# A change to a kernel

A Trainium2 kernel in Tile. Each change is traced through the code before it is run; then its result is given, and at the end why.

## The inputs

From the reference program:

~~~python
D_MODEL = 1024
BATCH = 1
SEQ = 1024
DEPTH = 1
DEC_BATCH = 8
DEC_SEQ = 1
PAST_LEN = 8192
PAGE_SIZE = 128
D_MIX = D_MODEL
N_MIXERS = 4
GROUP_W = D_MIX // N_MIXERS
HEADS_PER_MIXER = 4
HEAD_DIM = GROUP_W // HEADS_PER_MIXER
IN_WIDTH = 8 * GROUP_W
CONV_A_WIDTH = 31
CONV_D_WIDTH = 3
POOL_WINDOWS = (2, 4, 8, 16)
POOL_BUF = max(POOL_WINDOWS) - 1
CHUNK = 128
D_FF = -(-8 * D_MODEL // (3 * 256)) * 256
N_MOD = 6
RMS_EPS = 1e-6
LN_EPS = 1e-5
kernel_name = 'hymba_conv_pool_gmlp_shortconv_decoder'
_first_inputs = setup_inputs
_narrow_inputs = setup_inputs
~~~

The reference program's inputs, by name, type and shape:

~~~text
x_prompt: float32 [1, 1024, 1024]
x_sample: float32 [8, 1, 1024]
c_prompt: float32 [1, 1024]
c_sample: float32 [8, 1024]
state_conv_a: float32 [1, 8, 30, 256]
state_pool_b: float32 [1, 8, 15, 256]
state_conv_d: float32 [1, 8, 2, 256]
w_ada: float32 [1, 1024, 6144]
b_ada: float32 [1, 6144]
g_pre_mix: float32 [1, 1024]
g_post_mix: float32 [1, 1024]
w_in: float32 [1, 1024, 2048]
conv_a_w: float32 [1, 31, 256]
conv_a_b: float32 [1, 256]
ln_a_g: float32 [1, 256]
ln_a_b: float32 [1, 256]
pool_w: float32 [1, 4, 64, 64]
pool_scale: float32 [1, 256]
ln_c_g: float32 [1, 256]
ln_c_b: float32 [1, 256]
sgu_w: float32 [1, 4, 128, 128]
sgu_b: float32 [1, 4, 128]
conv_d_w: float32 [1, 3, 256]
w_out: float32 [1, 1024, 1024]
g_pre_ffn: float32 [1, 1024]
g_post_ffn: float32 [1, 1024]
w_gate: float32 [1, 1024, 2816]
w_up: float32 [1, 1024, 2816]
w_down: float32 [1, 2816, 1024]
~~~

## The kernel

This version passes the check below. Parts that the changes do not touch are left out, as marked.

~~~python
import numpy as np
import concourse.bacc as bacc
import concourse.bass as bass
import concourse.tile as tile
from concourse import mybir
from concourse.bass_utils import run_bass_kernel_spmd
F32 = mybir.dt.float32
F32R = mybir.dt.float32r
I32 = mybir.dt.int32
AF = mybir.ActivationFunctionType
ALU = mybir.AluOpType
P = 128
D = 1024
KD = 8
SEQ = 1024
ND = 8
T = SEQ + ND
GW = 256
DFF = 2816
W = 344
NC = 3
NT = DFF // P
KH = NT // 2
CW = (256, 256, 260, 260)
CO = (0, 256, 512, 772)
CP = (256, 256, 260, 252)
CM = 260
G0 = 512
ORDER_GU = ("P1", "P6", "P5", "P7", "P2", "P3", "P4")
ORDER_DN = ("P1", "P6", "P7", "P4", "P5", "P3", "P2")
NP = 3
RMS_EPS = 1e-6
LN_EPS = 1e-5
VB, VGPRE, VGPOST, VGFFN, VGPF = 0, 48, 56, 64, 72
VCAW, VCAB, VLAG, VLAB, VPS, VCDW, VINVW, VEPS, VW00, VB0 = 80, 142, 144, 146, 148, 150, 156, 158, 159, 161
NV = 163
IN_ORDER = [2, 0, 3, 1]
def build(nc, tc, a, o, dr):
    from contextlib import ExitStack
    ctx = ExitStack()
    with ctx:
        const = ctx.enter_context(tc.tile_pool(name="const", bufs=1))
        big = ctx.enter_context(tc.tile_pool(name="big", bufs=1))
        sm = ctx.enter_context(tc.tile_pool(name="sm", bufs=2))
        pp = ctx.enter_context(tc.tile_pool(name="pp", bufs=8, space=bass.MemoryType.PSUM))
        def psum():
            return pp.tile([P, 512], F32, tag="ps", name="ps")
        tagof, keep, rings = {}, [], {}
        def bt(shape, dt, tag, name):
            t = big.tile(shape, dt, tag=tag, name=name)
            tagof[id(t)] = tag
            keep.append(t)
            return t
        def ring(nm, n=3):
            i = rings.get(nm, 0)
            rings[nm] = (i + 1) % n
            return f"{nm}{i}"
        free = []
        wrs = ["wr0", "wr1", "wr2"]
        def slot(shape, name, dt=F32):
            return bt(shape, dt, free.pop(0), name)
        def drop(*tiles):
            for t in tiles:
                free.append(tagof.pop(id(t)))
        def load(shape, src, name, tag=None):
            t = const.tile(shape, F32, name=name, tag=tag or name)
            nc.sync.dma_start(out=t, in_=src)
            return t
        sides = []
        def step():
            for g in list(sides):
                if next(g, "end") == "end":
                    sides.remove(g)
        def drain(g):
            if g in sides:
                sides.remove(g)
            for _ in g:
                pass
        def put(dst, src, n=2):
            def g():
                for _ in range(n):
                    yield
                nc.sync.dma_start(out=dst, in_=src)
            sides.append(g())
        cs = sm.tile([P, KD, 32], F32, tag="tmp", name="cs", bufs=4)
        nc.sync.dma_start(out=cs, in_=a["c"])
        xk = [big.tile([P, T], F32, tag=f"y{k}", name=f"x{k}") for k in range(KD)]
        def x_load(part):
            for k in range(KD):
                if part == 0:
                    nc.sync.dma_start(out=xk[k][:, 0:2 * W], in_=a["xa"][k])
                else:
                    nc.sync.dma_start(out=xk[k][:, 2 * W:T], in_=a["xb"][k])
        x_load(0)
        vec = load([P, NV], a["vec"], "vec")
        ident = load([P, P], a["ident"], "ident")
        ones = const.tile([P, P], F32, name="ones")
        nc.vector.memset(ones, 1.0)
        def v(i, n=1):
            return vec[:, i:i + n]
        def fetch(src, kt, n):
            raw = bt([P, kt, n], F32, wrs.pop(0), "wr")
            nc.sync.dma_start(out=raw, in_=src)
            return raw
        def split(raw, kt, n, hi=None, lo=None, lo_eng=None):
            if hi is None:
                hi = bt([P, kt, n], F32R, ring("wh"), "wh")
                lo = bt([P, kt, n], F32R, ring("wl"), "wl")
            nc.scalar.copy(out=hi, in_=raw)
            (lo_eng or nc.gpsimd).tensor_tensor(out=lo, in0=raw, in1=hi.bitcast(F32), op=ALU.subtract)
            wrs.append(tagof.pop(id(raw)))
            return hi, lo
        stream = []
        inflight = []
        ready = []
        def add_weights(src, kt=KD, n=P, tags=None, lo_eng=None):
            stream.append((src, kt, n, tags, lo_eng))
        def w_fetch():
            if stream:
                e = stream.pop(0)
                inflight.append((fetch(*e[:3]), e))
        def w_split():
            if not inflight:
                w_fetch()
            raw, (src, kt, n, tags, lo_eng) = inflight.pop(0)
            hi = lo = None
            if tags is not None:
                hi = bt([P, kt, n], F32R, tags[0], "whx")
                lo = bt([P, kt, n], F32R, tags[1], "wlx")
            ready.append(split(raw, kt, n, hi, lo, lo_eng))
        def w_next():
            if inflight or stream:
                w_split()
            w_fetch()
        def w_take():
            if not ready:
                w_next()
            return ready.pop(0)
        def mm3(out, w, x, start, stop, more=False):
            (wh, wl), (xh, xl) = w, x
            nc.tensor.matmul(out, wh, xh, start=start, stop=False, skip_group_check=more)
            nc.tensor.matmul(out, wh, xl, start=False, stop=False, skip_group_check=more)
            nc.tensor.matmul(out, wl, xh, start=False, stop=stop, skip_group_check=more)
        def cols(c):
            return slice(W * c, W * c + W)
        def npc(c):
            return W if c < 2 else W - ND
        DS = slice(W - ND, W)
        sig = sm.tile([P, KD, 32], F32, tag="tmp", name="csig", bufs=4)
        nc.scalar.activation(out=sig, in_=cs, func=AF.Sigmoid)
        csil = const.tile([P, KD, 32], F32, tag="q3", name="csil")
        nc.vector.tensor_tensor(out=csil, in0=cs, in1=sig, op=ALU.mult)
        mod = const.tile([P, 12, 4, 9], F32, name="mod")
        gmul = {}
        for nm in ("g1", "gt1", "g2", "gt2"):
            gmul[nm] = const.tile([P, KD, 9], F32, name=nm)
        def ada_fetch(s, q, start=False):
            if start:
                t = big.tile([P, 2, 4, P], F32, tag=("y8", "y9", "y11", "y13")[q] if s % 2 else f"t{q}", name="adas")
            else:
                t = bt([P, 2, 4, P], F32, wrs.pop(0), "wr")
            nc.sync.dma_start(out=t, in_=a["wada"][s, q])
            return t
        def ada_mm(acc, q, piece):
            for kk in range(2):
                k = 2 * q + kk
                for g in range(4):
                    nc.tensor.matmul(acc[32 * g:32 * g + 32, :P], csil[:, k, :], piece[:, kk, g, :], start=(k == 0), stop=(k == KD - 1))
        def ada_evac(acc, eng):
            st = sm.tile([P, P], F32, tag="ada", name="ada", bufs=1)
            (eng.copy if eng is nc.scalar else eng.tensor_copy)(out=st, in_=acc[:, :P])
            return st
        def ada_turn(st):
            tp = psum()
            nc.tensor.transpose(tp[:, :P], st, ident)
            return tp
        def ada_finish(s, st, tp=None):
            tp = tp or ada_turn(st)
            tv = tp[:, :P].rearrange("p (g r) -> p g r", g=4)[:, :, 0:9]
            nc.vector.tensor_tensor(out=mod[:, s], in0=tv, in1=v(VB + 4 * s, 4)[:, :, None].to_broadcast([P, 4, 9]), op=ALU.add)
            if s < 4:
                t0 = 2 * s
                nc.vector.scalar_tensor_tensor(out=gmul["g1"][:, t0:t0 + 2], in0=mod[:, s, 2:4], scalar=1.0,
                                               in1=v(VGPRE + t0, 2)[:, :, None].to_broadcast([P, 2, 9]), op0=ALU.add, op1=ALU.mult)
            else:
                t = s - 4
                nc.gpsimd.tensor_scalar(out=gmul["gt1"][:, t], in0=mod[:, s, 0], scalar1=v(VGPOST + t), scalar2=None, op0=ALU.mult)
                nc.gpsimd.tensor_scalar(out=gmul["g2"][:, t], in0=mod[:, s, 2], scalar1=1.0, scalar2=v(VGFFN + t),
                                        op0=ALU.add, op1=ALU.mult)
                nc.gpsimd.tensor_scalar(out=gmul["gt2"][:, t], in0=mod[:, s, 3], scalar1=v(VGPF + t), scalar2=None, op0=ALU.mult)
        def ada_rest():
            cur = ada_fetch(4, 0)
            st = None
            for s in range(4, 12):
                for q in range(4):
                    yield
                    if q == 0:
                        acc = psum()
                    ada_mm(acc, q, cur)
                    wrs.append(tagof.pop(id(cur)))
                    if (s, q) != (11, 3):
                        cur = ada_fetch(s + (q + 1) // 4, (q + 1) % 4)
                    if q == 0 and st is not None:
                        ada_finish(s - 1, st)
                st = ada_evac(acc, nc.scalar)
            yield
            ada_finish(11, st)
        def sh1(k):
            return mod[:, k // 2, k % 2]
        def sh2(k):
            return mod[:, 4 + k, 1]
        def newton(vv, y, t, p, out):
            nc.vector.tensor_scalar(out=t.bitcast(I32), in0=vv.bitcast(I32), scalar1=1, scalar2=None, op0=ALU.logical_shift_right)
            nc.vector.tensor_scalar(out=y.bitcast(I32), in0=t.bitcast(I32), scalar1=-1.0, scalar2=float(0x5F3759DF),
                                    op0=ALU.mult, op1=ALU.add)
            nc.vector.tensor_tensor(out=t, in0=y, in1=y, op=ALU.mult)
            nc.vector.tensor_tensor(out=t, in0=vv, in1=t, op=ALU.mult)
            nc.vector.tensor_scalar(out=p, in0=t, scalar1=0.375, scalar2=-1.25, op0=ALU.mult, op1=ALU.add)
            nc.vector.tensor_tensor(out=t, in0=p, in1=t, op=ALU.mult)
            nc.vector.scalar_tensor_tensor(out=y, in0=t, scalar=1.875, in1=y, op0=ALU.add, op1=ALU.mult)
            newton_step(vv, y, t, out)
        def newton_step(vv, y, t, out):
            nc.vector.tensor_tensor(out=t, in0=y, in1=y, op=ALU.mult)
            nc.vector.scalar_tensor_tensor(out=t, in0=vv, scalar=-0.5, in1=t, op0=ALU.mult, op1=ALU.mult)
            nc.vector.scalar_tensor_tensor(out=out, in0=t, scalar=1.5, in1=y, op0=ALU.add, op1=ALU.mult)
        def small_rsqrt(src, n, out, scale, eps):
            m = src.shape[0]
            vv = sm.tile([P, 9], F32, tag="nv", name="nv")[:m, :n]
            y = sm.tile([P, 9], F32, tag="ny", name="ny")[:m, :n]
            t = sm.tile([P, 9], F32, tag="nt", name="nt")[:m, :n]
            p = sm.tile([P, 9], F32, tag="np", name="np")[:m, :n]
            nc.vector.tensor_scalar(out=vv, in0=src, scalar1=scale, scalar2=eps, op0=ALU.mult, op1=ALU.add)
            newton(vv, y, t, p, out)
        def wide_r(S, tag, W=W, root=True):
            ps = psum()
            nc.tensor.matmul(ps[:, :W], ones, S, start=True, stop=True)
            y = sm.tile([P, W], F32, tag="nw1", name="nw1", bufs=1)
            t = sm.tile([P, W], F32, tag="nw2", name="nw2", bufs=1)
            r = vv = const.tile([P, W], F32, tag=tag, name="r")
# ... lines 240 to 244 left out
            else:
                p = sm.tile([P, W], F32, tag="tmp", name="nw3", bufs=4)[:, :W]
# ... lines 247 to 249 left out
        def compact_r(S, n, out):
            nb = -(-n // P)
            offs = [min(P * b, n - P) for b in range(nb)]
            m9 = sm.tile([P, 9], F32, tag="ns", name="ns")
            for b0 in range(0, nb, 4):
                ps = psum()
                bs = range(b0, min(b0 + 4, nb))
                for b in bs:
# ... lines 258 to 260 left out
            r9 = sm.tile([P, 9], F32, tag="nr", name="nr")
            small_rsqrt(m9[:, :nb], nb, r9[:, :nb], 1.0 / D, RMS_EPS)
            yield
            for b0 in range(0, nb, 4):
                ps = psum()
                w0 = 0
                for b in range(b0, min(b0 + 4, nb)):
                    dg = sm.tile([P, P], F32, tag="dg", name="dg")
# ... lines 269 to 275 left out
        def w0_fetch(q):
            w0[q] = fetch(a["w_first"][q], 2, 4 * P)
        def w0_split(q, lo_eng=None):
            hi = lo = None
            if q == 3:
                hi = big.tile([P, 2, 4 * P], F32R, tag="y14", name="w0h")
                lo = big.tile([P, 2, 4 * P], F32R, tag="y15", name="w0l")
            w0[q] = split(w0[q], 2, 4 * P, hi, lo, lo_eng=lo_eng)
        def first_w(j):
            return lambda k: tuple(t[:, k % 2, P * j:P * j + P] for t in w0[k // 2])
        for j, n in enumerate(IN_ORDER):
            w_in[n] = first_w(j)
        def tile_w(w):
            return lambda k: (w[0][:, k], w[1][:, k])
        rx = big.tile([P, 2 * W], F32, tag="y12", name="rx")
        Sx = big.tile([P, 2 * W], F32, tag="y10", name="Sx")
        def x_stat(S, cl, sq_tile, eng):
            for k in range(KD):
                if k == 0:
                    nc.scalar.activation(out=S, in_=xk[k][:, cl], func=AF.Square)
                else:
                    sq = sq_tile(k)
                    nc.scalar.activation(out=sq, in_=xk[k][:, cl], func=AF.Square)
                    eng.tensor_tensor(out=S, in0=S, in1=sq, op=ALU.add)
        def rx_out(dst):
            return lambda ps, t0, n: nc.scalar.copy(out=dst[:, t0:t0 + n], in_=ps[:, :n])
        st_pieces = {}
        def next_slice(s):
            w0_fetch(s)
            for q in range(4):
                st_pieces[s, q] = ada_fetch(s, q, True)
        next_slice(0)
        x_stat(Sx, slice(0, 2 * W), lambda k: big.tile([P, 2 * W], F32, tag=f"y{13 if k % 2 else 11}", name="sqx"), nc.vector)
        comp = compact_r(Sx, 2 * W, rx_out(rx))
        next(comp)
        hh = [big.tile([P, T], F32R, tag=f"h{k}", name=f"hh{k}") for k in range(KD)]
        hl = [big.tile([P, T], F32R, tag=f"h{8 + k}", name=f"hl{k}") for k in range(KD)]
        yt = {}
        def modulate(src, G, S, r, hi, lo, k, c):
            for _ in modulate_steps(src, G, S, r, hi, lo, k, c):
                pass
        def modulate_steps(src, G, S, r, hi, lo, k, c):
            n0 = npc(c)
            tmp = sm.tile([P, W], F32, tag="tmp", name="tmp", bufs=4)
            nc.vector.scalar_tensor_tensor(out=tmp[:, :n0], in0=src[:, :n0], scalar=G[:, k, 0:1], in1=r[:, :n0],
                                           op0=ALU.mult, op1=ALU.mult)
            yield
            nc.scalar.activation(out=hi[:, :n0], in_=tmp[:, :n0], func=AF.Identity, bias=S(k)[:, 0:1])
            nc.vector.scalar_tensor_tensor(out=lo[:, :n0], in0=tmp[:, :n0], scalar=S(k)[:, 0:1], in1=hi[:, :n0].bitcast(F32),
                                           op0=ALU.add, op1=ALU.subtract)
            if c == 2:
                td = sm.tile([P, ND], F32, tag="td", name="td", bufs=2)
                nc.gpsimd.tensor_tensor(out=td, in0=src[:, DS], in1=G[:, k, 1:9], op=ALU.mult)
                nc.gpsimd.tensor_tensor(out=td, in0=td, in1=r[:, DS], op=ALU.mult)
                nc.gpsimd.tensor_tensor(out=td, in0=td, in1=S(k)[:, 1:9], op=ALU.add)
                nc.gpsimd.tensor_copy(out=hi[:, DS], in_=td)
                nc.gpsimd.tensor_tensor(out=lo[:, DS], in0=td, in1=hi[:, DS].bitcast(F32), op=ALU.subtract)
        for j in range(2):
            add_weights(a["w_v"][j], 4, GW, tags=(f"y{8 + 2 * j}", f"y{9 + 2 * j}"))
        for n in (6, 7, 4, 5, 12, 14, 13, 15, 10, 11):
            add_weights(a["w_in"][n])
        for n in range(KD):
            add_weights(a["w_out"][n], tags=(f"h{2 * n - 2}", f"h{2 * n - 1}") if n > 1 else None, lo_eng=nc.gpsimd if n % 2 else nc.vector)
        accs = [(IN_ORDER[j], 0) for j in range(4)] + [(IN_ORDER[j], 1) for j in range(3)]
        first = {}
        def hx(k, c):
            return hh[k][:, cols(c)], hl[k][:, cols(c)]
        def h_tiles(k2, c):
            gs = [h_tile(k, c) for k in k2]
            for g in gs:
                next(g)
            for g in gs:
                next(g, None)
        def h_tile(k, c):
            return modulate_steps(xk[k][:, cols(c)], gmul["g1"], sh1, rx[:, cols(c)] if c < 2 else rx2, hh[k][:, cols(c)], hl[k][:, cols(c)], k, c)
        def ks(s):
            return 2 * s, 2 * s + 1
        acc = psum()
        for q in range(4):
            ada_mm(acc, q, st_pieces.pop((0, q)))
        w0_split(0)
        st = ada_evac(acc, nc.scalar)
        next_slice(1)
        next(comp)
        next_slice(2)
        tp = ada_turn(st)
        next(comp, None)
        ada_finish(0, st, tp)
        for c in range(2):
            h_tiles(ks(0), c)
        for key in accs:
            first[key] = psum()
        for s in range(4):
            for j, (n, c) in enumerate(accs):
                for k in ks(s):
                    mm3(first[n, c][:, :W], w_in[n](k), hx(k, c), k == 0, k == KD - 1)
                if s == 2 and j == 5:
                    Sx2 = sm.tile([P, W], F32, tag="nw1", name="Sx2", bufs=1)
                    x_stat(Sx2, slice(2 * W, T), lambda k: sm.tile([P, W], F32, tag="tmp", name="sqx", bufs=4), nc.vector)
                    rx2 = const.tile([P, W], F32, tag="p3", name="rx2")
                    comp = compact_r(Sx2, W, rx_out(rx2))
                    w_split()
                    w_split()
                if s < 3:
                    if j == 0:
                        w0_split(s + 1)
                        acc = psum()
                    for q in ((0, 1, 2, 3), (0, 1, 2), (0, 1, 2))[s] if j == 1 else (3,) if j == 3 and s else ():
                        ada_mm(acc, q, st_pieces.pop((s + 1, q)))
                    if j == (3 if s else 1):
                        st = ada_evac(acc, nc.scalar)
                    if j == (4 if s else 2):
                        ada_finish(s + 1, st)
                        for cc in range(2):
                            h_tiles(ks(s + 1), cc)
                        if s == 0:
                            next_slice(3)
                            w_fetch()
                            x_load(1)
                        if s == 1:
                            w_fetch()
        sgut = load([P, 4, P], a["sgut"], "sgut", "p0")
        sgub = load([P, 2, P], a["sgub"], "sgub", "q0")
        lnc = load([P, 2, GW], a["lnc"], "lnc", "p2")
        lncg, lncb = lnc[:, 0], lnc[:, 1]
        poolw = load([P, 2, P], a["poolw"], "poolw", "q1")
        icnt = load([P, 2, 16], a["icnt"], "icnt")
        sta = load([P, 2, ND, 31], a["sta"], "sta", "p1")
        stb = load([P, 2, ND, 16], a["stb"], "stb", "q2")
        std = load([P, 2, ND, 3], a["std"], "std")
        nc.gpsimd.affine_select(out=sgut, in_=sgut, pattern=[[0, 4], [1, P]], compare_op=ALU.is_ge, fill=0.0, base=0,
                                channel_multiplier=-1)
        def ytiles(k, th, tl):
            yt[k] = (bt([P, 2, G0], F32R, th, f"ya{k}"), bt([P, 2, T - G0], F32R, tl, f"yb{k}"))
        def y_parts(k, t0, t1):
            for g, (b0, b1) in enumerate(((0, G0), (G0, T))):
                s0, s1 = max(t0, b0), min(t1, b1)
                if s0 < s1:
                    yield yt[k][g][:, 0, s0 - b0:s1 - b0], yt[k][g][:, 1, s0 - b0:s1 - b0], slice(s0 - t0, s1 - t0)
        def y_split(k, src, tk, lo_eng=None):
            for hi, lo, s in y_parts(k, tk.start, tk.stop):
                nc.scalar.copy(out=hi, in_=src[:, s])
                (lo_eng or nc.vector).tensor_tensor(out=lo, in0=src[:, s], in1=hi.bitcast(F32), op=ALU.subtract)
        za, ca = {}, {}
        state = {}
        sg = {}
        def a_start(i):
            za[i] = big.tile([P, 30 + SEQ], F32, tag=f"y{12 + i}", name=f"za{i}")
            nc.gpsimd.memset(za[i][:, 0:30], 0.0)
            sg[i] = big.tile([P, T], F32, tag=f"t{i}", name="sg")
        def gate(i):
            def fn(ps, c):
                nc.scalar.activation(out=sg[i][:, cols(c)], in_=ps[:, :W], func=AF.Sigmoid)
            return fn
        def value(i):
            def fn(ps, c):
                n0 = npc(c)
                nc.vector.tensor_tensor(out=za[i][:, 30 + W * c:30 + W * c + n0], in0=ps[:, :n0], in1=sg[i][:, W * c:W * c + n0], op=ALU.mult)
                if c == 2:
                    nc.vector.tensor_tensor(out=sta[:, i, :, 30], in0=ps[:, DS], in1=sg[i][:, SEQ:T], op=ALU.mult)
            return fn
        def conv_a(per):
            for i in range(2):
                acc = ca[i] = big.tile([P, T], F32, tag=f"y{14 + i}", name=f"ca{i}")
                nc.vector.tensor_scalar(out=acc[:, :SEQ], in0=za[i][:, 0:SEQ], scalar1=v(VCAW + 31 * i), scalar2=v(VCAB + i),
                                        op0=ALU.mult, op1=ALU.add)
                for j in range(1, 31):
                    nc.vector.scalar_tensor_tensor(out=acc[:, :SEQ], in0=za[i][:, j:j + SEQ], scalar=v(VCAW + 31 * i + j),
                                                   in1=acc[:, :SEQ], op0=ALU.mult, op1=ALU.add)
                    if (j - 1) % per[i] == per[i] - 1:
                        yield
                nc.sync.dma_start(out=o["nap"][:, i], in_=za[i][:, SEQ:SEQ + 30])
            nc.sync.dma_start(out=o["nas"], in_=sta[:, :, :, 1:31])
            for i in range(2):
                t = sm.tile([P, ND, 31], F32, tag="nrm", name="cad", bufs=4)
                nc.gpsimd.tensor_tensor(out=t, in0=sta[:, i], in1=v(VCAW + 31 * i, 31)[:, None, :].to_broadcast([P, ND, 31]), op=ALU.mult)
                nc.vector.tensor_reduce(out=ca[i][:, SEQ:T], in_=t, axis=mybir.AxisListType.X, op=ALU.add)
                nc.vector.tensor_scalar(out=ca[i][:, SEQ:T], in0=ca[i][:, SEQ:T], scalar1=v(VCAB + i), scalar2=None, op0=ALU.add)
            yield
            for i in range(2):
                ytiles(i, f"y{12 + i}", f"t{4 + i}")
            nrm = ln_a((0, 1, 2, 3))
            yield from pause(3)
            ln_a_back((0, 1, 2, 3), nrm)
            state["a0"] = True
            yield
            nrm = ln_a((4, 5, 6, 7))
            yield from pause(3)
            ln_a_back((4, 5, 6, 7), nrm)
            yield
            nrm = ln_a((8,))
            yield from pause(5)
            ln_a_back((8,), nrm)
        def pause(n):
            for _ in range(n):
                yield
        def ln_a(grp):
            ng = len(grp)
            m = P if grp[0] < 8 else ND
            mv = sm.tile([P, 4, 2], F32, tag="mv", name="mv")
            rs = sm.tile([P, 4], F32, tag="rs", name="rs")
            pss = []
            for j, b in enumerate(grp):
                if j % 2 == 0:
                    ps = psum()
                o0 = GW * (j % 2)
                pss.append(ps[:, o0:o0 + GW])
                for i in range(2):
                    nc.tensor.transpose(ps[:m, o0 + P * i:o0 + P * i + P], ca[i][:, P * b:P * b + m], ident)
            for j, b in enumerate(grp):
                st = sm.tile([P, 6], F32, tag="bst", name="bst")
                nc.vector.bn_stats(out=st[:m], in_=pss[j][:m])
                nc.vector.bn_aggr(out=mv[:m, j], in_=st[:m])
            small_rsqrt(mv[:m, :ng, 1], ng, rs[:m, :ng], 1.0, LN_EPS)
            nrm = []
            for j, b in enumerate(grp):
                nr = sm.tile([P, GW], F32, tag="nrm", name="nrm", bufs=4)
                nrm.append(nr)
                nc.vector.tensor_scalar(out=nr[:m], in0=pss[j][:m], scalar1=mv[:m, j, 0:1], scalar2=rs[:m, j:j + 1],
                                        op0=ALU.subtract, op1=ALU.mult)
            return nrm
        def ln_a_back(grp, nrm):
            m = P if grp[0] < 8 else ND
            t0 = P * grp[0]
            nn = m * len(grp)
            tk = slice(t0, t0 + nn)
            for i in range(2):
                ps = psum()
                for j, b in enumerate(grp):
                    nc.tensor.transpose(ps[:, P * j:P * j + m], nrm[j][:m, P * i:P * i + P], ident[:m, :m])
                nc.scalar.activation(out=ca[i][:, tk], in_=ps[:, :nn], func=AF.Silu, scale=v(VLAG + i), bias=v(VLAB + i))
                y_split(i, ca[i][:, tk], tk, nc.gpsimd if grp[0] == 8 or i else nc.vector)
        vn, cu = {}, {}
        vds = {}
        def c_start():
            for j in range(2):
                vn[j] = big.tile([P, 4, GW], F32, tag=f"t{2 + j}", name=f"vn{j}")
        def v_units(wv):
            for grp in ((0, 1, 2, 3), (4,), (5, 6, 7), (8,)):
                ng = len(grp)
                m = P if grp[0] < 8 else ND
                mv = sm.tile([P, 4, 2], F32, tag="mv", name="mv")
                rs = sm.tile([P, 4], F32, tag="rs", name="rs")
                pss = []
                for j, b in enumerate(grp):
                    ps = psum()
                    pss.append(ps)
                    for k in range(KD):
# ... lines 524 to 528 left out
                    st = sm.tile([P, 6], F32, tag="bst", name="bst")
# ... lines 530 to 533 left out
                for j, b in enumerate(grp):
                    if b == 8:
                        vds[0] = sm.tile([P, GW], F32, tag="nrm", name="vd", bufs=4)[:ND]
# ... lines 537 to 540 left out
        def uu(i):
            def fn(ps, c):
                if c == 0:
                    cu[i] = big.tile([P, T], F32, tag=f"t{i}", name=f"cu{i}")
                nc.scalar.copy(out=cu[i][:, cols(c)], in_=ps[:, :W])
            return fn
        def sgu(i):
            ytiles(4 + i, f"y{8 + 2 * i}", f"y{9 + 2 * i}")
            for hb in range(2):
                ps = psum()
                for hd in range(2):
                    for b in range(4):
# ... lines 553 to 555 left out
                t = const.tile([P, 4, P], F32, tag="p3", name="sgt")
# ... lines 557 to 559 left out
                if hb == 1:
                    ps = psum()
                    nc.tensor.transpose(ps[:, :ND], vds[0][:, P * i:P * i + P], ident[:ND, :ND])
                    td = sm.tile([P, ND], F32, tag="td", name="td", bufs=2)
                    nc.vector.tensor_scalar(out=td, in0=ps[:, :ND], scalar1=v(VW00 + i), scalar2=v(VB0 + i), op0=ALU.mult, op1=ALU.add)
                    nc.vector.tensor_tensor(out=cu[i][:, SEQ:T], in0=cu[i][:, SEQ:T], in1=td, op=ALU.mult)
                yield
                y_split(4 + i, cu[i][:, 512 * hb:], slice(512 * hb, T), nc.gpsimd) if hb else y_split(4 + i, cu[i][:, :512], slice(0, 512), nc.gpsimd)
        zb = {}
        def bb(i):
            def fn(ps, c):
                if c == 0:
                    zb[i] = big.tile([P, 16 + SEQ], F32, tag="y3" if i else "y0", name="z")
                    nc.vector.memset(zb[i][:, 0:16], 0.0)
                n0 = npc(c)
                nc.scalar.copy(out=zb[i][:, 16 + W * c:16 + W * c + n0], in_=ps[:, :n0])
                if c == 2:
                    nc.scalar.copy(out=stb[:, i, :, 15], in_=ps[:, DS])
            return fn
        def pool(i):
            z = zb[i]
            put(o["nbp"][:, i], z[:, SEQ + 1:SEQ + 16], 1)
            sa = big.tile([P, 16 + SEQ], F32, tag="y1", name="sa")
            sb = big.tile([P, 16 + SEQ], F32, tag="t0" if i else "y2", name="sb")
            n = SEQ + 16
            hp = slice(64, P)
            nc.gpsimd.tensor_tensor(out=sa[:, 1:n], in0=z[:, 1:n], in1=z[:, 0:n - 1], op=ALU.add)
# ... lines 587 to 597 left out
            sd = sm.tile([P, ND], F32, tag="td", name="td", bufs=2)
# ... lines 599 to 601 left out
            t16 = sm.tile([P, 16], F32, tag="t16", name="t16")
# ... lines 603 to 607 left out
            ytiles(2 + i, f"y{4 + 2 * i}", f"y{5 + 2 * i}")
            for src, t0, nn in ((sb[:, 16:528], 0, 512), (sb[:, 528:n], 512, 512), (sd, SEQ, ND)):
                ps = psum()
                nc.tensor.matmul(ps[:, :nn], poolw[:, i], src, start=True, stop=True)
                for hi, lo, s in y_parts(2 + i, t0, t0 + nn):
# ... lines 613 to 618 left out
        def dc(i):
            def fn(ps, c):
                if c == 0:
                    zd[i] = big.tile([P, 2 + SEQ], F32, tag="t3" if i else "t1", name="zd")
                    nc.vector.memset(zd[i][:, 0:2], 0.0)
                n0 = npc(c)
                nc.scalar.copy(out=zd[i][:, 2 + W * c:2 + W * c + n0], in_=ps[:, :n0])
                if c == 2:
                    nc.scalar.copy(out=std[:, i, :, 2], in_=ps[:, DS])
            return fn
        def dh(i):
            def fn(ps, c):
                n0 = npc(c)
                sl = zd[i][:, 2 + W * c:2 + W * c + n0]
                nc.vector.tensor_tensor(out=sl, in0=ps[:, :n0], in1=sl, op=ALU.mult)
                if c == 2:
                    nc.vector.tensor_tensor(out=std[:, i, :, 2], in0=ps[:, DS], in1=std[:, i, :, 2], op=ALU.mult)
            return fn
        def conv_d(i):
            cd[i] = big.tile([P, T], F32, tag="t0" if i else "t2", name="cd")
            put(o["ndp"][:, i], zd[i][:, SEQ:SEQ + 2], 2)
            for dst, src in ((cd[i][:, :SEQ], [zd[i][:, j:j + SEQ] for j in range(3)]), (cd[i][:, SEQ:T], [std[:, i, :, j] for j in range(3)])):
                nc.vector.tensor_scalar(out=dst, in0=src[0], scalar1=v(VCDW + 3 * i), scalar2=None, op0=ALU.mult)
                for j in (1, 2):
                    nc.vector.scalar_tensor_tensor(out=dst, in0=src[j], scalar=v(VCDW + 3 * i + j), in1=dst, op0=ALU.mult, op1=ALU.add)
                yield
            if i == 1:
                put(o["nds"], std[:, :, :, 1:3], 2)
        def db(i):
            def fn(ps, c):
                if c == 0:
                    ytiles(6 + i, f"y{2 * i}", f"y{2 * i + 1}")
                sl = cd[i][:, cols(c)]
                nc.vector.tensor_tensor(out=sl, in0=ps[:, :W], in1=sl, op=ALU.mult)
                y_split(6 + i, sl, cols(c))
            return fn
        def proj(n, c, fn):
            if (n, c) in first:
                ps = first.pop((n, c))
            else:
                ps = psum()
                for k in range(KD):
                    mm3(ps[:, :W], w_in[n](k), hx(k, c), k == 0, k == KD - 1)
                step()
            fn(ps, c)
# ... lines 664 to 692 left out
        for i, _ in enumerate(vu):
# ... lines 694 to 724 left out
        def wo_tile(n):
            while len(wo) <= n:
                wo.append(w_take())
            return wo[n]
        V = nc.vector
        BL = (("P1", "P2"), ("B12", "P3"))
        def room(n):
            while len(free) < n:
                yield
        def compact(S, w, wait=4):
            offs = [min(P * b, w - P) for b in range(-(-w // P))]
            nb = len(offs)
            m9 = sm.tile([P, 9], F32, tag="ns", name="ns")
            ps = psum()
            for b, t0 in enumerate(offs):
                nc.tensor.matmul(ps[:, P * b:P * b + P], S[:, t0:t0 + P], ones, start=True, stop=True)
            V.tensor_copy(out=m9[:, :nb], in_=ps[:, :P * nb].rearrange("p (b j) -> p b j", j=P)[:, :, 0])
            r9 = sm.tile([P, 9], F32, tag="nr", name="nr")
            small_rsqrt(m9[:, :nb], nb, r9[:, :nb], 1.0 / D, RMS_EPS)
            dg = sm.tile([P, 3, P], F32, tag="tmp", name="dg", bufs=4)
            for b in range(nb):
                V.tensor_scalar(out=dg[:, b], in0=ident, scalar1=r9[:, b:b + 1], scalar2=None, op0=ALU.mult)
            yield from pause(wait)
            ps = psum()
            for b, t0 in enumerate(offs):
                skip = P * b - t0
                nc.tensor.matmul(ps[:, t0 + skip:t0 + P], ones, dg[:, b, skip:], start=True, stop=True)
            return ps
        def sq_tile(Q, src, n):
            nc.scalar.activation(out=Q[:, n if n < 2 else 2 + n % 2], in_=src, func=AF.Square)
        def sq_add(Q, n, eng):
            if n % 2 and n > 1:
                eng.tensor_tensor(out=Q[:, 0:2], in0=Q[:, 0:2], in1=Q[:, 2:4], op=ALU.add)
            if n == KD - 1:
                eng.tensor_tensor(out=Q[:, 0], in0=Q[:, 0], in1=Q[:, 1], op=ALU.add)
        def squares(Q, halves, eng, each=1):
            for n2 in range(4):
                nc.scalar.activation(out=Q[:, 0:2] if n2 == 0 else Q[:, 2:4], in_=halves[n2 // 2][:, 2 * (n2 % 2):2 * (n2 % 2) + 2], func=AF.Square)
                sq_add(Q, 2 * n2 + 1, eng)
                yield from pause(each)
        def times_r(out, x, r, w):
            V.tensor_tensor(out=out, in0=x, in1=r[:, None, :w].to_broadcast([P, 4, w]), op=ALU.mult)
        hB, TB = {}, {}
        def split_t(g, p, src, eng):
            yield from room(2)
            w = src.shape[-1]
            hi, lo = slot([P, 4, w], f"th{p}", F32R), slot([P, 4, w], f"tl{p}", F32R)
            nc.scalar.copy(out=hi, in_=src)
            yield
            yield
            eng.tensor_tensor(out=lo, in0=src, in1=hi.bitcast(F32), op=ALU.subtract)
            TB[g, p] = (hi, lo)
# ... lines 777 to 832 left out
        MS = [m for k in range(KH) for m in (k, k + KH)]
        SB, PB, raws = {}, {}, {}
        def s_fetch(m):
            yield from room(2)
            raws[m] = [slot([P, 2, 4 * P], "wraw") for _ in range(2)]
            for t, nm in zip(raws[m], ("w_gate", "w_up")):
                nc.sync.dma_start(out=t.rearrange("p b (k n) -> p (b k) n", n=P), in_=a[nm][m])
        def split_s(name, src, eng):
            yield from room(1)
            t = slot([P, 2, 4 * P], name, F32R)
            nc.scalar.copy(out=t[:, 0], in_=src)
            eng.tensor_tensor(out=t[:, 1], in0=src, in1=t[:, 0].bitcast(F32), op=ALU.subtract)
            return t
        def plain_build(i):
            m = MS[i]
            if m not in raws:
                yield from s_fetch(m)
            for r in range(2):
                for b in range(2):
                    PB[m, r, b] = yield from split_s("plain", raws[m][r][:, b], nc.gpsimd)
                    yield
                drop(raws[m][r])
            yield from s_fetch(MS[i + 1])
        def s_build(i):
# ... lines 857 to 861 left out
            s1, s2, s3, s4 = (const.tile([P, 4 * P], F32, tag=f"p{q}", name="ssum") for q in range(4))
            def first(p, src, eng):
                SB[m, p] = yield from split_s(f"s{p}", src, eng)
                yield from pause(2)
            yield from first("P1", a11, nc.gpsimd)
            V.tensor_tensor(out=s1, in0=a21, in1=a22, op=ALU.add)
            V.tensor_tensor(out=s2, in0=s1, in1=a11, op=ALU.subtract)
            yield from first("P6", s2, nc.gpsimd)
            yield from first("P5", s1, V)
            V.tensor_tensor(out=s3, in0=a11, in1=a21, op=ALU.subtract)
            yield from first("P7", s3, nc.gpsimd)
            if i + 1 < NT:
                yield from s_fetch(MS[i + 1])
            yield from first("P2", a12, V)
            V.tensor_tensor(out=s4, in0=a12, in1=s2, op=ALU.subtract)
            drop(ra)
            yield from first("P3", s4, nc.gpsimd)
            yield from first("P4", a22, V)
            drop(rb)
        KO = (4, 5, 2, 3, 6, 7, 0, 1)
        free.extend(["t0", "t1", "t2", "t3", "h0", "h1", "h14", "h15"])
        w_next()
        for c in range(4):
# ... lines 885 to 890 left out
            Q = slot([P, 4, w], "sq")
            held = {}
            def out_mm(n, part):
                if n not in held:
                    held[n] = psum()
                o0 = (c % 2) * w
                for i, k in list(enumerate(KO))[part]:
                    x = yt[k][c // 2]
                    mm3(held[n][:, :w], tile_w(wo_tile(n))(k), (x[:, 0, o0:o0 + w], x[:, 1, o0:o0 + w]), i == 0, i == KD - 1)
            for n in range(KD):
# ... lines 901 to 916 left out
                G = gmul["gt1"]
# ... lines 918 to 926 left out
                def builders():
                    yield from pause(6)
                    for i in range(NP):
                        yield from plain_build(i)
                sides.append(builders())
        ev, at = {}, {}
        def act_tile(m):
            if m not in at:
                at[m] = slot([P, 2, 2, CM], "act")
                nc.gpsimd.memset(at[m][:, :, 0, CW[0]:], 0.0)
            return at[m]
        def wait_for(*keys):
            for d, k in keys:
                while k not in d:
                    step()
        def plain_unit(m, c):
# ... lines 943 to 946 left out
            t = act_tile(m)
            bank = [psum(), psum()]
            for r in range(2):
                for b in range(2):
                    wait_for((PB, (m, r, b)), (TB, (g, BL[j][b])))
                    s, (th, tl) = PB[m, r, b], TB[g, BL[j][b]]
                    for k in range(4):
                        mm3(bank[r][:, :w], (s[:, 0, P * k:P * k + P], s[:, 1, P * k:P * k + P]), (th[:, k], tl[:, k]), b == 0 and k == 0, b == 1 and k == 3)
                    step()
                if r == 0:
                    sg = sm.tile([P, CM], F32, tag="nrm", name="sg", bufs=4)[:, :w]
                    nc.scalar.activation(out=sg, in_=bank[0][:, :w], func=AF.Silu)
            V.tensor_tensor(out=t[:, j, g, :w], in0=bank[1][:, :w], in1=sg, op=ALU.mult)
        def gu_mm(bank, m, p, g, start):
            s, (th, tl) = SB[m, p], TB[g, p]
            for k in range(4):
                mm3(bank[:, :CW[2 * g]], (s[:, 0, P * k:P * k + P], s[:, 1, P * k:P * k + P]), (th[:, k], tl[:, k]), start and k == 0, k == 3, not start)
        def gu_unit(m, p, g):
            w = CW[2 * g]
            if p == "P1":
                ev[m, g] = e = {}
                e["s1"] = sm.tile([P, CM], F32, tag="nrm", name="s1", bufs=4)[:, :w]
                e["u2"] = sm.tile([P, W], F32, tag="tmp", name="u2", bufs=4)[:, :w]
                e["u3"] = const.tile([P, CM], F32, tag=f"q{g}", name="u3")[:, :w]
                e["sg"] = const.tile([P, CM], F32, tag=f"q{2 + g}", name="sg")[:, :w]
            e = ev[m, g]
            b = {"P1": "X", "P2": "X", "P6": "Y", "P7": "Y", "P4": "Y", "P5": "W", "P3": "W"}[p]
            first = p in ("P1", "P6", "P5")
            if first:
                e[b] = psum()
            gu_mm(e[b], m, p, g, first)
            ps = e[b][:, :w]
            if p == "P1":
# ... lines 980 to 1031 left out
        def sums():
            for g, key in ((0, (1, "P2")), (1, (1, "P3"))):
                while key not in TB:
                    yield
                yield from t_sums(g)
        steps = [(p, k) for p in ORDER_DN for k in range(KH)]
        raw, S2, T2 = {}, {}, {}
        SSRC = {"P6": 1, "P7": 2, "P5": 0, "P3": 3}
        TSRC = {"P1": ("a", None), "P6": ("t", 1), "P7": ("t", 2), "P4": ("t", 3), "P5": ("t", 0), "P3": ("b", 1), "P2": ("b", 0)}
        def d_load(i):
            p, k = steps[i]
            while k not in stored or p in SSRC and k not in summed:
                yield
            yield from room(2)
            raw[i] = x = slot([P, 2, 520], "draw")
            src = dr["s", k][:, SSRC[p]] if p in SSRC else a["w_down"][k + (KH if p != "P1" else 0), :, (512 if p == "P4" else 0):(1024 if p == "P4" else 512)]
            nc.sync.dma_start(out=x[:, 0, :512], in_=src)
            nm, j = TSRC[p]
            src = dr[nm, k] if j is None else dr[nm, k][:, j]
            nc.sync.dma_start(out=x[:, 1].rearrange("p (g n) -> p g n", g=2), in_=src)
        def d_make(i):
            k = steps[i][1]
            yield from room(2)
            x = raw.pop(i)
            s, t = slot([P, 2, 512], "ds", F32R), slot([P, 2, 520], "dt", F32R)
            nc.scalar.copy(out=t[:, 0], in_=x[:, 1])
            nc.scalar.copy(out=s[:, 0], in_=x[:, 0, :512])
            part[i] = k, x, s, t
        def d_low(i):
            k, x, s, t = part.pop(i)
            V.tensor_tensor(out=t[:, 1], in0=x[:, 1], in1=t[:, 0].bitcast(F32), op=ALU.subtract)
            (V if k % 2 else nc.gpsimd).tensor_tensor(out=s[:, 1], in0=x[:, 0, :512], in1=s[:, 0].bitcast(F32), op=ALU.subtract)
            drop(x)
            S2[i], T2[i] = s, t
        def d_mm(bank, i, mp, g, start, stop, more=False):
            s, t, w = S2[i], T2[i], CW[2 * g]
            mm3(bank[:, :w], (s[:, 0, P * mp:P * mp + P], s[:, 1, P * mp:P * mp + P]), (t[:, 0, CM * g:CM * g + w], t[:, 1, CM * g:CM * g + w]), start, stop, more)
        part = {}
        def feeder():
# ... lines 1071 to 1076 left out
                    yield
                else:
                    yield from d_make(make)
                    if make - 1 in part:
                        d_low(make - 1)
                    make += 1
                    yield
                    if now[0] + 3 > make:
                        d_low(make - 1)
            for i in list(part):
                d_low(i)
        now, LEAD = [0], [6]
        fd = feeder()
        sides.append(sums())
        pm = MS[:NP]
        seq = [(m, c) for m in pm[:2] for c in range(2)] + [(m, 2) for m in pm[:2]] + [(m, c) for m in pm[2:] for c in range(3)] + [(m, 3) for m in pm]
        for q, (m, c) in enumerate(seq):
            if q == len(seq) - NP - 2:
                sides.append(s_build(NP))
            plain_unit(m, c)
            if c == 1 and m == pm[-1]:
                drop(*TB.pop((0, "B12")))
            if c == 3:
                drop(*(PB.pop((m, r, b)) for r in range(2) for b in range(2)))
                if m >= KH:
                    sides.append(pair_store(m - KH))
        drop(*TB.pop((1, "B12")))
        for i in range(NP, NT):
            m = MS[i]
            last = i + 1 == NT
            while not free:
                step()
            act_tile(m)
            if last:
                sides.append(fd)
            for j, p in enumerate(ORDER_GU):
                for g in range(2):
                    wait_for((SB, (m, p)), (TB, (g, p)))
                    gu_unit(m, p, g)
                    if j == 0 and g == 0 and not last:
                        sides.append(s_build(i + 1))
                    if last:
                        drop(*TB.pop((g, p)))
                    step()
                drop(SB.pop((m, p)))
            if m >= KH:
                sides.append(pair_store(m - KH))
        C = {}
        GT = gmul["gt2"]
        def final(c, lo, hi, wait, ends=False):
            w, n0 = CW[c], CP[c]
            yield from room(3)
            x1 = [slot([P, 4, w], "x1") for _ in range(2)]
            for i in range(2):
                nc.sync.dma_start(out=x1[i], in_=dr["x", c, i])
            Q = slot([P, 4, w], "sq")
            yield from squares(Q, (lo, hi), V, 0)
            for i, t in enumerate((lo, hi)):
                for n in range(4):
                    nc.scalar.mul(out=t[:, n, :n0], in_=t[:, n, :n0], mul=GT[:, 4 * i + n, 0:1])
                if c == 3:
                    nc.gpsimd.tensor_tensor(out=t[:, :, n0:], in0=t[:, :, n0:], in1=GT[:, 4 * i:4 * i + 4, 1:9], op=ALU.mult)
            yield from pause(wait)
            r = yield from compact(Q[:, 0], w, 3)
            drop(Q)
            for i, t in enumerate((lo, hi)):
                times_r(t, t, r, w)
                yield
                nc.gpsimd.tensor_tensor(out=x1[i], in0=x1[i], in1=t, op=ALU.add)
            yield
            for i in range(2):
                yield
                nc.sync.dma_start(out=o[f"y{c // 2}"][c % 2, i], in_=x1[i])
            drop(*x1, lo, hi)
        BANK = {"P1": "X", "P6": "Y", "P7": "Y", "P4": "Y", "P5": "W", "P3": "W"}
        for p in ORDER_DN[:-1]:
            first = p in ("P1", "P6", "P5")
            if first:
                banks = [psum() for _ in range(8)]
            nm = {"P1": "s1", "P6": "u2", "P7": "u3", "P4": "c21", "P5": "u3", "P3": "u2"}[p]
            for k in range(KH):
                i = now[0]
                while i not in S2:
                    step()
                for u in range(8):
                    g, q = u // 4, u % 4
                    w = CW[2 * g]
                    d_mm(banks[u], i, q, g, first and k == 0, k == KH - 1, not first)
                    if k == KH - 1:
                        if q == 0 and p in ("P1", "P6", "P7", "P4"):
                            while not free:
                                step()
                            C[nm, g] = slot([P, 4, w], nm)
                        ps, dst = banks[u][:, :w], C[nm, g][:, q]
                        if p == "P1":
                            if q % 2:
                                nc.scalar.copy(out=dst, in_=ps)
                            else:
                                V.tensor_copy(out=dst, in_=ps)
                        else:
                            V.tensor_tensor(out=dst, in0=ps, in1=dst if p in ("P5", "P3") else C["s1", g][:, q], op=ALU.add)
                    if u == 3:
                        now[0] = i
                        step()
                now[0] = i + 1
                drop(S2.pop(i), T2.pop(i))
                step()
            if p == "P4":
                LEAD[0] = 14
        sides.append(final(3, C["u2", 1], C["u3", 1], 5))
        base = now[0]
        banks = [psum() for _ in range(4)]
        for k in range(KH):
            while base + k not in S2:
                step()
            w = CW[2]
            for q in range(4):
                d_mm(banks[q], base + k, q, 1, k == 0, k == KH - 1)
                if k == KH - 1:
                    V.tensor_tensor(out=C["s1", 1][:, q], in0=banks[q][:, :w], in1=C["s1", 1][:, q], op=ALU.add)
            if k == 3:
                sides.append(final(1, C["u2", 0], C["u3", 0], 6))
            step()
        sides.append(final(2, C["s1", 1], C["c21", 1], 3))
        w = CW[0]
        while len(free) < 3:
            step()
        x1 = [slot([P, 4, w], "x1") for _ in range(2)]
        for i in range(2):
            nc.sync.dma_start(out=x1[i], in_=dr["x", 0, i])
        Q = slot([P, 4, w], "sq")
        c21 = C["c21", 0]
        for q in range(4):
            ps = psum()
            for k in range(KH):
                d_mm(ps, base + k, q, 0, k == 0, k == KH - 1)
                if k in (3, 7):
                    step()
            s1 = C["s1", 0][:, q]
            V.tensor_tensor(out=s1, in0=ps[:, :w], in1=s1, op=ALU.add)
            if q == 0:
                for n in range(4):
                    sq_tile(Q, c21[:, n], n)
                    sq_add(Q, n, nc.gpsimd)
                    nc.scalar.mul(out=c21[:, n], in_=c21[:, n], mul=GT[:, 4 + n, 0:1])
            sq_tile(Q, s1, 4 + q)
            sq_add(Q, 4 + q, V)
            nc.scalar.mul(out=s1, in_=s1, mul=GT[:, q, 0:1])
            if q < 3:
                step()
        while sides:
            step()
        r = None
        gen = compact(Q[:, 0], w, 0)
        try:
            while True:
                next(gen)
# ... lines 1234 to 1242 left out
def _layout(inp):
# ... lines 1244 to 1251 left out
    tiles = []
# ... lines 1253 to 1271 left out
    for off, nm in ((VGPRE, "g_pre_mix"), (VGPOST, "g_post_mix"), (VGFFN, "g_pre_ffn"), (VGPF, "g_post_ffn")):
        vec[:, off:off + 8] = f(nm)[0].reshape(8, P).T
    vec[:, VCAW:VCAW + 62] = f("conv_a_w")[0].reshape(31, 2, P).transpose(2, 1, 0).reshape(P, 62)
    for off, nm in ((VCAB, "conv_a_b"), (VLAG, "ln_a_g"), (VLAB, "ln_a_b"), (VPS, "pool_scale")):
        vec[:, off:off + 2] = f(nm)[0].reshape(2, P).T
    vec[:, VCDW:VCDW + 6] = f("conv_d_w")[0].reshape(3, 2, P).transpose(2, 1, 0).reshape(P, 6)
# ... lines 1278 to 1289 left out
    def st(nm, n):
        s = np.zeros((P, 2, ND, n), np.float32)
        s[..., :n - 1] = f(nm)[0].reshape(ND, n - 1, 2, P).transpose(3, 2, 0, 1)
        return s
# ... lines 1294 to 1301 left out
OUTS = {"y0": (2, 2, P, 4, CW[0]), "y1": (2, 2, P, 4, CW[2]), "nap": (P, 2, 30), "nbp": (P, 2, 15), "ndp": (P, 2, 2), "nas": (P, 2, ND, 30),
        "nbs": (P, 2, ND, 15), "nds": (P, 2, ND, 2), "nv": (ND, GW)}
def kernel(**inputs):
    arrays = _layout(inputs)
    nc = bacc.Bacc("TRN2", target_bir_lowering=False, num_devices=1, dynamic_dma_scratch_size=1024)
    a = {k: nc.dram_tensor(f"in_{k}", w.shape, F32, kind="ExternalInput").ap() for k, w in arrays.items()}
    o = {k: nc.dram_tensor(f"out_{k}", s, F32, kind="ExternalOutput").ap() for k, s in OUTS.items()}
    dr = {}
    for c in range(4):
        for i in range(2):
            dr["x", c, i] = nc.dram_tensor(f"x1_{c}_{i}", (P, 4, CW[c]), F32, kind="Internal").ap()
    for k in range(KH):
        dr["a", k] = nc.dram_tensor(f"a_{k}", (P, 2, CM), F32, kind="Internal").ap()
        dr["s", k] = nc.dram_tensor(f"s_{k}", (P, 4, 4 * P), F32, kind="Internal").ap()
        dr["b", k] = nc.dram_tensor(f"b_{k}", (P, 2, 2, CM), F32, kind="Internal").ap()
        dr["t", k] = nc.dram_tensor(f"t_{k}", (P, 4, 2, CM), F32, kind="Internal").ap()
# ... lines 1318 to 1323 left out
    sa = lambda nm: r[nm].transpose(2, 3, 1, 0).reshape(1, ND, r[nm].shape[3], GW)
    return (y[None, :SEQ].copy(), y[SEQ:, None].copy(), pr("out_nap"), pr("out_nbp"), pr("out_ndp"),
            sa("out_nas"), sa("out_nbs"), sa("out_nds"), r["out_nv"].reshape(1, ND, 1, GW))
~~~

## The check

Each version is built for the chip and then run in the instruction-level simulator with its race detector on. The run must end, and the outputs must be finite and agree with the reference within bounds. A version can fail by a data race, a semaphore race, a deadlock, NaN or inf, wrong values, a read of memory that it has not written, or a refusal by the build. The simulator fills memory that was never written with NaN and refuses most reads of bytes that still belong to an earlier tile. Tile gives a tile its slot at its first write; tiles of one tag take their slots in the order in which the code first writes them, while other ready work may be reordered; a deadlock over slots is found when the kernel is built.

## Change 1, to the kernel above

~~~diff
--- before.py
+++ after.py
@@ -42,9 +42,14 @@
         const = ctx.enter_context(tc.tile_pool(name="const", bufs=1))
         big = ctx.enter_context(tc.tile_pool(name="big", bufs=1))
         sm = ctx.enter_context(tc.tile_pool(name="sm", bufs=2))
-        pp = ctx.enter_context(tc.tile_pool(name="pp", bufs=8, space=bass.MemoryType.PSUM))
+        pp = ctx.enter_context(tc.tile_pool(name="pp", bufs=1, space=bass.MemoryType.PSUM))
         def psum():
-            return pp.tile([P, 512], F32, tag="ps", name="ps")
+            return pp.tile([P, 512], F32, tag="ps", name="ps", bufs=6)
+        def psum_two():
+            return pp.tile([P, 1024], F32, tag="pc", name="pc", bufs=1)
+        def psum_eight():
+            two = psum_two()
+            return [psum() for _ in range(6)] + [two[:, :512], two[:, 512:]]
         tagof, keep, rings = {}, [], {}
         def bt(shape, dt, tag, name):
             t = big.tile(shape, dt, tag=tag, name=name)
@@ -363,8 +368,9 @@
         ada_finish(0, st, tp)
         for c in range(2):
             h_tiles(ks(0), c)
-        for key in accs:
-            first[key] = psum()
+        two = psum_two()
+        for key, bank in zip(accs, [psum() for _ in range(5)] + [two[:, :512], two[:, 512:]]):
+            first[key] = bank
         for s in range(4):
             for j, (n, c) in enumerate(accs):
                 for k in ks(s):
@@ -436,12 +442,13 @@
             return fn
         def conv_a(per):
             for i in range(2):
-                acc = ca[i] = big.tile([P, T], F32, tag=f"y{14 + i}", name=f"ca{i}")
-                nc.vector.tensor_scalar(out=acc[:, :SEQ], in0=za[i][:, 0:SEQ], scalar1=v(VCAW + 31 * i), scalar2=v(VCAB + i),
+                ca[i] = big.tile([P, T], F32, tag=f"y{14 + i}", name=f"ca{i}")
+                acc = psum_two()
+                nc.vector.tensor_scalar(out=acc, in0=za[i][:, 0:SEQ], scalar1=v(VCAW + 31 * i), scalar2=v(VCAB + i),
                                         op0=ALU.mult, op1=ALU.add)
                 for j in range(1, 31):
-                    nc.vector.scalar_tensor_tensor(out=acc[:, :SEQ], in0=za[i][:, j:j + SEQ], scalar=v(VCAW + 31 * i + j),
-                                                   in1=acc[:, :SEQ], op0=ALU.mult, op1=ALU.add)
+                    nc.vector.scalar_tensor_tensor(out=acc if j < 30 else ca[i][:, :SEQ], in0=za[i][:, j:j + SEQ],
+                                                   scalar=v(VCAW + 31 * i + j), in1=acc, op0=ALU.mult, op1=ALU.add)
                     if (j - 1) % per[i] == per[i] - 1:
                         yield
                 nc.sync.dma_start(out=o["nap"][:, i], in_=za[i][:, SEQ:SEQ + 30])
@@ -1152,7 +1159,7 @@
         for p in ORDER_DN[:-1]:
             first = p in ("P1", "P6", "P5")
             if first:
-                banks = [psum() for _ in range(8)]
+                banks = psum_eight()
             nm = {"P1": "s1", "P6": "u2", "P7": "u3", "P4": "c21", "P5": "u3", "P3": "u2"}[p]
             for k in range(KH):
                 i = now[0]
~~~

### Trace

1. The hunks, in order.
 - Pool `pp`: default `bufs` 8 → 1. Tag `ps` gets 6 slots of `[P, 512]`. A new tag `pc` has one slot of `[P, 1024]`. `psum_eight` gives six `ps` tiles and the two halves of one `pc` tile.
 - `first`: the seven banks become five `ps` and two halves of a `pc` tile.
 - `conv_a`: the running sum moves from `ca[i][:, :SEQ]` (tags `y14`, `y15`) to a `pc` tile. Tap 30 writes `ca[i]`.
 - Down projection: `banks` comes from `psum_eight()`.

2. Space and shape. `ps` takes 6 × 2048 = 12288 bytes per partition and `pc` takes 1024 × 4 = 4096. The sum is 16384, exactly the eight 2 KiB banks. The slot sizes are multiples of a bank, so `two[:, :512]` and `two[:, 512:]` each cover one bank, and no matmul output (344 columns at most) crosses a boundary. The per-tile `bufs` argument has the same form as `bufs=4` on `sm.tile`. This closes by the byte count.

3. `first`. `accs` has 4 + 3 = 7 keys and the list has 5 + 2 = 7 banks, so `zip` drops none. Index 5 is `(0, 1)` on the lower half, and index 6 is `(3, 1)` on the upper. Does a start flag in one half clear the other? The Trainium skill's PSUM page limits the clearing to the 2 KiB bank that holds the output, and the halves are different banks. They are safe.

4. Slots during the first loop. Five `ps` are held. At `j == 0`, `acc = psum()` takes the sixth. `ada_evac` reads it before `ada_finish` asks for `tp`, so `tp` takes the sixth after that release. For s = 0 the order is matmuls and evacuation at j = 1, turn at j = 2; for s = 1 and 2 it is evacuation at j = 3, turn at j = 4. Before the change it was seven held and the eighth cycling: the same slack of one. `compact_r` for `rx2` is only created there; the printed lines show one `ps` per group of blocks, and W = 344 gives one group. One slot serves it.

5. Handover of `pc` from `first` to `conv_a`. The first `pc` tile is released after both `(0, 1)` and `(3, 1)` are evacuated by `fn(ps, c)`. Does an evacuation depend on the convolution? `value(0)` fills `za[0]`, which must precede tap 0 anyway. The other half, `gate(1)`, is a ScalarE sigmoid into `sg[1]` (tag `t1`), and its input is the finished group. Neither needs `ca` or the new `pc` tile. No cycle exists.

6. Legality of the taps. Tap 0 reads `za[i]` from SBUF and writes fp32 PSUM. Taps 1 to 29 have in0 in SBUF, in1 = `acc` in PSUM, and a scalar pointer in SBUF. The PSUM page allows VectorE one tensor input from PSUM and 4-byte writes; both hold. The operand spans two banks contiguously. The skill's advanced page permits reads over several banks, and its SBUF page measured VectorE reads and fp32 writes that reach the next bank of the same partition. No GpSimd instruction or DMA touches `acc`; the `nap` DMA reads `za`. The operand is legal.

7. Values of the taps. Tap 0 writes all 1024 columns; taps j = 1, 15 and 29 update exactly in place. At j = 30 the output is `ca[i][:, :SEQ]` and in1 is the sum through tap 29. All 31 taps are present in the same fp32 order. `ca[i][:, SEQ:T]` is written by the later `tensor_reduce` before `ln_a((8,))` reads it. The first write of `ca[i]` now comes later, but no printed tile of `y14` or `y15` falls between `w0h`/`w0l` and it. For i = 1 the new `pc` tile waits on tap 30 of i = 0, already earlier work.

8. Does the long hold of `pc` starve anything? Between `first` and the down projection only `conv_a` asks for `pc`. Other work has six `ps`. `v_units` holds four for its largest group; `ada_rest` may hold one across yields, and its `tp` makes six. A projection tile that queues behind them releases without a later PSUM tile. Lines 524 to 533 are partly left out, but no printed line pushes the need past six.

9. Output projection. `held` keeps an accumulator per `n`, and `KO` puts mixer A's k = 0, 1 last, so partial sums can wait on `ln_a`. `ln_a` with four blocks holds two banks at once, and `ln_a_back` one at a time. So four open `held` tiles fit beside `ln_a`, while five or more waiting on it would not. How many are opened lies in lines 901 to 916, which are left out. This remains a real uncertainty, with no printed fault.

10. Gate and up. `plain_unit` holds two banks. `gu_unit` opens X, Y and W for g = 0 and 1: after P5 exactly six live. P7, P2, P3 and P4 reuse these banks. The next m asks for X after P2 has finished with it. The printed queue of plain units includes c = 3 for every `pm`, so the norms supplying `TB` precede this loop. `s_build`'s printed lines use no PSUM. Six is enough.

11. Down projection. At P1, u = 0 to 5 are `ps`, and u = 6 and 7 are the halves. At k = 10 each is read out, so P6's `pc` tile can start after both halves are read. P6, P7 and P4 keep one set; P5 and P3 keep the next. Each half has its own bank, so `more` accumulation keeps its bits. No `final` is queued before P3 ends. Then P2 takes four `ps`; `final(3)` and `final(1)` hold at most one `compact` bank each at a time: six. The tail's single `ps` beside finals also fits.

12. Ordering. Each half is an access to a tracked tile, and DVE reading u = 6 beside PE writing u = 7 touches different banks. Re-use of a bank waits on the tile's release. No race appears.

13. Weighing. No certain fault was found. The riskiest new access is the first write of `conv_a`'s `pc` tile, closed by `(0, 1)` and `(3, 1)` being evacuated independently of it. The remaining risk is a slot deadlock in the output projection if the left-out lines open more than four accumulators ahead. The forecast is a pass.

Verdict before the run: it passes the check (chance of passing: 73 in 100).

### Result

The version passed the check.

## Why change 1 passed

A near version deadlocked:

~~~text
DeadlockException: Deadlock detected!
Tile ps_286 (needed by I-402, InstMatmult from kernel.py::146) is waiting for a slot of tag 'ps' (without tag= or offset=, a tile's tag is its name) of pool 'pp' (bufs=6); all of that tag's slots are held by ps_280, ps_281, ps_282, ps_283, ps_284, ps_285.
Tile wr_887 (needed by I-888, InstDMACopy from kernel.py::108) is waiting for a slot of tag 'wr0' of pool 'big' (bufs=1); all of that tag's slots are held by wr_364.
If the tiles on a line above must be live at the same time, raise bufs= for their tag or give some of them another tag.
  line 1324, in kernel: with tile.TileContext(nc) as tc:
~~~

From that version to this one:

~~~diff
--- before.py
+++ after.py
@@ -369,6 +369,7 @@
         for c in range(2):
             h_tiles(ks(0), c)
-        for key in accs:
-            first[key] = psum()
+        two = psum_two()
+        for key, bank in zip(accs, [psum() for _ in range(5)] + [two[:, :512], two[:, 512:]]):
+            first[key] = bank
         for s in range(4):
             for j, (n, c) in enumerate(accs):
~~~

The place most likely to break was the seven accumulators of `first` under a `ps` tag with 6 slots. `accs` has 4 + 3 = 7 keys. None is finished before s = 3 supplies k = 7, and `proj` evacuates them only after that, so all seven are live together. A further slot must also cycle for `acc` and the transpose in `ada_finish`.

The passing line `zip(accs, [psum() for _ in range(5)] + [two[:, :512], two[:, 512:]])` holds five `ps` slots and leaves the sixth cycling. The last two keys take the two banks of the `pc` tile.

The near version kept `first[key] = psum()` for all seven. Its message has `ps_286`, needed by matmul I-402, waiting while `ps_280` to `ps_285` hold all six slots. Those are seven consecutive names, likely the seven accumulators. Each holder needs later matmuls, which come behind the blocked one. The `wr_887` line is likely a consequence further down.

The deciding rule, live tiles of a tag may not exceed its `bufs`, comes from the message; the count comes from the code. `conv_a` and `psum_eight` stand outside the lines that differ, and the pass covers them too.

The trace in hindsight. The forecast was right. Step 4 decided it: five `ps` held, one cycling, the same slack as seven of eight before.

Step 4 has one false detail: "At `j == 0`, `acc = psum()` takes the sixth". That is only the tile call; Tile gives the slot at the first write, the `ada_mm` at `j == 1`. The finding stands. Step 2 also has a false detail: "344 columns at most" holds for the matmuls into the halves of the `pc` tile, but `pool` writes `ps[:, :nn]` with nn = 512. That fills one bank exactly, so no boundary is crossed.

Step 13 names `conv_a`'s handover as the riskiest access, while the near run broke at `first`, which steps 3 and 4 had closed. Steps 8, 9 and 10 rested partly on left-out lines. The result settles step 9's doubt about a slot deadlock in the output projection, and the PSUM counts of steps 8 and 10, for the build. The chip itself was not run.

To carry over. When a PSUM tag's `bufs` is cut, count the accumulators that stay open together plus the slots that transient tiles need meanwhile, at every place that opens a set, and check that the count fits `bufs` or that each surplus one has been moved to another tag.
